# A change to a kernel

A Trainium2 kernel in raw Bass. Each change is traced through the code before it is run; then its result is given, and at the end why.

## The inputs

From the reference program:

~~~python
D_MODEL = 1024
BATCH = 1
SEQ = 256
DEPTH = 2
NORM_EPS = 1e-6
GLA_HEADS = 4
GLA_DV = D_MODEL // 8
GLA_DK = GLA_DV // 2
GLA_LOWRANK = 16
GLA_TAU = 16.0
GLA_CHUNK = 64
NSA_HEADS = 8
NSA_KV_GROUPS = 2
NSA_HEAD_DIM = D_MODEL // 16
CMP_BLOCK = 32
CMP_STRIDE = 16
CMP_HIDDEN = 4 * NSA_HEAD_DIM
SEL_BLOCK = 64
N_SELECT = 8
WINDOW = 512
Q_BLOCK = 128
D_INNER = 2 * D_MODEL
SSM_HEAD_DIM = 64
SSM_HEADS = D_INNER // SSM_HEAD_DIM
SSM_GROUPS = 4
SSM_STATE = 128
CONV_K = 4
SSM_CHUNK = 64
CONV_CH = D_INNER + 2 * SSM_GROUPS * SSM_STATE
FFN_DENSE = ((8 * D_MODEL // 3 + 127) // 128) * 128
N_EXPERTS = 8
TOP_K = 2
FFN_EXPERT = 7 * D_MODEL // 2
N_EVEN = (DEPTH + 1) // 2
N_ODD = DEPTH // 2
HYB_SPLITS = (GLA_HEADS * GLA_DK, GLA_HEADS * GLA_DK, GLA_HEADS * GLA_DV, GLA_LOWRANK, GLA_HEADS * GLA_DV,
              NSA_HEADS * NSA_HEAD_DIM, 6 * NSA_KV_GROUPS * NSA_HEAD_DIM, 3 * NSA_HEADS)
HYB_IN = sum(HYB_SPLITS)
SSM_SPLITS = (D_INNER, CONV_CH, SSM_HEADS)
def setup_inputs(seed=0):
    out = dict(first_inputs(seed))
    for name, value in second_inputs(seed + 1).items():
        if name != "x":
            out[name + "_2"] = value
    return out
def setup_inputs(seed=0):
    import zlib
    import numpy as np
    out = dict(_drawn_inputs(seed))
    spreads = {}
    factors = {'gla_gk_bias': 5.545,
     'nsa_cmp_pe': 5.256,
     'dense_mod_b': 2.887,
     'ssm_conv_b': 4.995,
     'ssm_d': 3.194,
     'moe_mod_b': 2.681,
     'gdn_norm_g_2': 8.0,
     'ffn_conv_b_2': 8.0}
    for name, (base, spread) in spreads.items():
        noise = np.random.default_rng([zlib.crc32(name.encode()), seed]).standard_normal(out[name].shape)
        drawn = base * np.exp(spread * noise) if base else spread * noise
        out[name] = __import__('jax').numpy.asarray(drawn.astype(out[name].dtype))
    for name, factor in factors.items():
        out[name] = (out[name] * factor).astype(out[name].dtype)
    return out
~~~

## The kernel

This version passes the check below. Parts that the changes do not touch are left out, as marked.

~~~python
import numpy as np
import concourse.bass as bass
from concourse import mybir
from concourse.alu_op_type import AluOpType as ALU
from contextlib import ExitStack, contextmanager
F32 = mybir.dt.float32
R32 = mybir.dt.float32r
AF = mybir.ActivationFunctionType
AX = mybir.AxisListType
D = 1024
T = 256
KC = 8
# ... lines 13 to 18 left out
ALPHA = 4.0 ** 0.25
FF = 2816
# ... lines 21 to 74 left out
    def up(self, event=None):
        self.n += self.by
        if event is not None:
            self.book.value[self.name, event] = self.n
        return self.sem, self.by
    def mark(self, event):
        self.book.value[self.name, event] = self.n
    def at(self, event):
        if self.book.counting:
            return self.sem, self.book.value.get((self.name, event), 1)
        return self.sem, self.book.value[self.name, event]
    def now(self):
        return self.sem, self.n
class Done:
    def then_inc(self, *sem):
        return self
DONE = Done()
NOTHING = (None, 0)
# ... lines 93 to 95 left out
    def wait_ge(self, sem, n):
        if n > self.passed.get(sem, 0):
            self.passed[sem] = n
            if self.e:
                self.e.wait_ge(sem, n)
    def matmul(self, o, lhsT, rhs, start=True, stop=True, skip=False):
        return self.e.matmul(o, lhsT, rhs, start=start, stop=stop, skip_group_check=skip) if self.e else DONE
    def transpose(self, o, i, ident):
        n = i.shape[0]
        return self.e.transpose(o, i, ident[0:n, 0:n]) if self.e else DONE
    def activation(self, o, i, f, **kw):
        return self.e.activation(o, i, f, **kw) if self.e else DONE
    def table(self):
        return self.e.preload_act_table_set("natural_log_exp_and_others") if self.e else DONE
    def tensor_tensor(self, o, a, b, op):
        return self.e.tensor_tensor(o, a, b, op) if self.e else DONE
    def tensor_scalar(self, o, a, s1, op0, s2=None, op1=None):
        if not self.e:
            return DONE
        return self.e.tensor_scalar(o, a, s1, None, op0) if op1 is None else self.e.tensor_scalar(o, a, s1, s2, op0, op1)
    def scalar_tensor_tensor(self, o, a, s, b, op0, op1):
        return self.e.scalar_tensor_tensor(o, a, s, b, op0, op1) if self.e else DONE
# ... lines 118 to 120 left out
        return self.e.tensor_reduce(o, i, AX.X, op, negate=negate) if self.e else DONE
# ... lines 122 to 125 left out
    def bn_stats(self, o, i):
        return self.e.bn_stats(o, i) if self.e else DONE
    def bn_aggr(self, o, i):
        return self.e.bn_aggr(o, i) if self.e else DONE
    def memset(self, o, v):
        return self.e.memset(o, v) if self.e else DONE
    def dma_start(self, o, i):
        return self.e.dma_start(o, i) if self.e else DONE
# ... lines 134 to 151 left out
    def __init__(self, i, t, was, signal=None, landed=NOTHING):
        self.i, self.t, self.was, self.landing, self.landed = i, t, was, signal, landed
# ... lines 154 to 158 left out
        self.now = [None] * len(self.tensors)
        self.next = 0
    def take(self, key, i=None):
        if i is None:
            i, self.next = self.next, (self.next + 1) % len(self.tensors)
        was = self.book.left.get((self.name, self.now[i]), NOTHING)
        assert self.book.counting or self.now[i] is None or was is not NOTHING, (self.now[i], key)
        self.now[i] = key
        self.book.place[self.name, key] = i
        return Place(i, self.tensors[i], was, self.landings[i] if self.landings else None)
    def of(self, key):
        i = self.book.place.get((self.name, key), 0) if self.book.counting else self.book.place[self.name, key]
        landed = self.landings[i].at(key) if self.landings else NOTHING
        return Place(i, self.tensors[i], NOTHING, None, landed)
    def leave(self, key, signal):
        self.book.left[self.name, key] = signal.now()
# ... lines 175 to 180 left out
    def take(self, key):
        i = self.numbers[self.k % len(self.numbers)]
        self.k += 1
        return self.ring.take(key, i)
# ... lines 185 to 189 left out
def r128(v):
    return v.rearrange("(r p) -> r p", p=128)
# ... lines 192 to 200 left out
    for _ in gen:
        pass
class Unit:
    def __init__(self, key, of, ks, cs, last, home=None, apart=0):
        self.apart = apart
        self.key, self.of, self.ks, self.cs, self.last, self.home = key, of, ks, cs, last, home
# ... lines 207 to 212 left out
def column_units(key, width, step, start=0, end=None):
    end = end or width
    return [Unit(key, (KC, width), slice(0, KC), slice(x, min(end, x + step)), min(end, x + step) == width) for x in range(start, end, step)]
def row_units(key, width, c0, per, last=True):
# ... lines 217 to 219 left out
class Stage:
    def __init__(self, c, name):
        self.c, self.name = c, name
        self.v, self.a = c.event_signal(name + "_vector"), c.event_signal(name + "_scalar")
        self.t, self.g = c.event_signal(name + "_tensor"), c.event_signal(name + "_gpsimd")
        self.all = (self.v, self.a, self.t, self.g)
        self.result, self.x_event = self, "X"
    def wait_for(self, e, event):
        for s in self.all:
            e.wait_ge(*s.at(event))
class Units:
    def __init__(self, S, name, units, size, stack=None, slots=None, buffers=None, depth=NUNIT):
        c = S.c
        self.depth = depth
        self.on_gpsimd = ()
        self.S, self.name, self.units = S, name, list(units)
# ... lines 236 to 254 left out
    def split_hi(self, e, n):
        u, S = self.units[n], self.S
        s = self.place(u)
        e.wait_ge(*s.landed)
        if n >= self.depth:
            e.wait_ge(*S.t.at((self.name, "used", n - self.depth)))
        e.activation(self.view(self.hi, n), u.raw(s.t), AF.Copy).then_inc(*S.a.up((self.name, "hi", n)))
    def low_signal(self, n):
        return self.S.g if n in self.on_gpsimd else self.S.v
    def split_lo(self, e, n):
        u, S = self.units[n], self.S
        s = self.place(u)
        e.wait_ge(*S.a.at((self.name, "hi", n)))
        e.tensor_tensor(self.view(self.lo, n), u.raw(s.t), self.view(self.hi, n).bitcast(F32), ALU.subtract).then_inc(*self.low_signal(n).up((self.name, "lo", n)))
        if u.last and not u.home:
            self.slots.leave(u.key, self.low_signal(n))
    def parts(self, e, n):
        e.wait_ge(*self.low_signal(n).at((self.name, "lo", n)))
# ... lines 273 to 281 stand in the diff
            m = e.matmul(o, y, hT[:, k, :], False, k == KC - 1)
        return m
    def rows(self, e, n, hT, hTl, o, h):
        hi, lo = self.parts(e, n)
        ks = self.units[n].ks
        hs = slice(h * 128, (h + 1) * 128)
# ... lines 288 to 310 left out
class Kit:
    def __init__(self, nc, io, cn, out):
        self.nc, self.io, self.cn, self.out = nc, io, cn, out
# ... lines 314 to 317 left out
        psum = [self.ctx.enter_context(nc.psum_tensor(f"ps{i}", [128, 512], F32)) for i in range(8)]
        self.psum = self.ring("psum", psum)
        self.banks = self.pool(range(8))
# ... lines 321 to 323 left out
        self.K = {}
        self.X = self.sb("X", [128, 2, D])
        self.xn = self.sb("xn", [128, 2, D])
# ... lines 327 to 334 left out
    def put(self, at, name, shape, dt=F32):
        with self.above(at) as stack:
            return self.sb(name, shape, stack, dt)
    def event_signal(self, name, by=1):
        s = Signal(self.book, self.ctx.enter_context(self.nc.semaphore(name)), name, by)
        self.signals.append(s)
        return s
# ... lines 342 to 350 left out
        self.K[name] = self.sb("k_" + (as_ or name), [128, self.cn[name].shape[1]], stack)
# ... lines 352 to 361 left out
    def load(self, e, key, src, of, pieces=None, slots=None):
# ... lines 363 to 368 left out
    def columns(self, e, key, w, c0, n, slots=None):
        self.load(e, key, w[:, c0:c0 + n].rearrange("(k p) n -> p k n", p=128), (KC, n), slots=slots)
    def rows(self, e, key, w, r0, n, slots=None):
# ... lines 372 to 384 left out
    e.tensor_scalar(c.xn[:, h, :], c.X[:, h, :], c.rst[:, h:h + 1], ALU.mult).then_inc(*S.v.up(("xn", h)))
def turn_tensor(c, e, S, src, ready):
    e.wait_ge(*c.ident_landed.at("ident"))
    for n in range(4):
        h, k0 = n // 2, n % 2 * 4
        ps = c.banks.take((S.name, "turned", n))
        e.wait_ge(*ps.was)
        e.wait_ge(*ready[n * len(ready) // 4])
        for k in range(4):
            m = e.transpose(ps.t[:, k * 128:(k + 1) * 128], src[:, h, (k0 + k) * 128:(k0 + k + 1) * 128], c.K["ident"])
        m.then_inc(*S.t.up(("turned", n)))
def modulated_piece(c, j):
    n, i = j // 2, j % 2
# ... lines 398 to 407 stand in the diff
        ps = c.psum.of((S.name, "turned", n))
        for i in range(2):
            e.tensor_scalar(x[:, i, :], ps.t[:, (i0 + i) * 128:(i0 + i + 1) * 128], s1[:, k + i:k + i + 1], ALU.mult, s2[:, k + i:k + i + 1], ALU.add).then_inc(*S.v.up(("modulated", j)))
    c.psum.leave((S.name, "turned", 2 * h), S.v)
def modulated_low(c, e, S, hT, hTl, h):
    for j in range(4 * h, 4 * h + 4):
# ... lines 414 to 437 stand in the diff
        ps = c.psum.of((S.name, "turned", n))
        e.wait_ge(*S.t.at(("turned", n)))
        e.activation(hT[:, k0:k0 + 4, h * 128:(h + 1) * 128], ps.t[:, :].rearrange("p (a t) -> p a t", t=128), AF.Copy).then_inc(*S.a.up(("HT", n)))
def turned_vector(c, e, S, hT, hTl):
    for n in range(4):
        h, k0 = n // 2, n % 2 * 4
        hs = slice(h * 128, (h + 1) * 128)
        ps = c.psum.of((S.name, "turned", n))
        e.wait_ge(*S.a.at(("HT", n)))
        e.tensor_tensor(hTl[:, k0:k0 + 4, hs], ps.t[:, :].rearrange("p (a t) -> p a t", t=128), hT[:, k0:k0 + 4, hs].bitcast(F32), ALU.subtract).then_inc(*S.v.up(("HT", n)))
        c.psum.leave((S.name, "turned", n), S.v)
def project_tensor(c, e, S, U, hi, lo, first, tiles, ready, banks=None, begin=None, after=None):
    count = len(tiles)
    o = {}
    def one(n, h):
        u_hi, u_lo = U.parts(e, first + n)
        hs = slice(h * 128, (h + 1) * 128)
        for f, g in enumerate(tiles[n]):
# ... lines 456 to 460 left out
            for i in range(2):
                cs = slice(i * 512, (i + 1) * 512)
# ... lines 463 to 466 left out
            for i in range(2):
                cs = slice(i * 512, (i + 1) * 512)
# ... lines 469 to 494 left out
def project_quarters(c, e, S, U, hi, lo, first, tiles, ready, banks=None, begin=None, after=None, hold=2):
    count = len(tiles)
    o = {}
    def one(n, h, i):
        u_hi, u_lo = U.parts(e, first + n)
        hs, cs = slice(h * 128, (h + 1) * 128), slice(i * 512, (i + 1) * 512)
# ... lines 501 to 539 left out
def gated_vector(c, e, S, U, name, then):
# ... lines 541 to 544 left out
    for h in range(2):
        for i in range(2):
            cs = slice(i * 512, (i + 1) * 512)
# ... lines 548 to 554 left out
            e.tensor_tensor(c.X[:, h, cs], c.X[:, h, cs], c.xn[:, h, cs], ALU.add).then_inc(*S.v.up(("X", h)))
    S.v.mark("gated")
def first(c):
    io, K, X, xn = c.io, c.K, c.X, c.xn
    S = c.first = Stage(c, "first")
# ... lines 560 to 562 left out
    parts = {
# ... lines 564 to 571 left out
    for l in range(2):
        parts[f"g{l}"] = [(f"gconv{l}", io["gdn_conv_w_2"][l].rearrange("j (r p) -> (j r) p", p=128))]
# ... lines 574 to 579 stand in the diff
        count[block] = sum(s.shape[0] for _, s in ps)
        cols[block] = c.sb("v_" + block, [128, count[block]])
        at = 0
# ... lines 583 to 595 stand in the diff
    rows = {b: beside[:, 0, i * 128:(i + 1) * 128] for i, b in enumerate(now)}
    rows.update({b: gates[0][:, i * 128:(i + 1) * 128] for i, b in enumerate(later)})
    accs = [gates[1], gates[2]]
    ident_landed, x_landed = c.event_signal("ident_landed", 16), c.event_signal("x_landed", 16)
    const_landed, p3_landed = c.event_signal("const_landed", 16), [c.event_signal(f"p3{i}_landed", 16) for i in range(3)]
    rows_landed = {b: c.event_signal(f"rows_{b}_landed", 16) for b in parts}
    c.ident_landed, c.x_landed, c.const_landed = ident_landed, x_landed, const_landed
    side = c.side = Stage(c, "side")
# ... lines 604 to 619 left out
        at = 0
        for _, s in parts[b]:
# ... lines 622 to 631 left out
        ps = pool.take(("cols", b))
# ... lines 633 to 637 left out
    def turned(e, b):
        ps = c.psum.of(("cols", b))
        e.wait_ge(*S.t.at(("cols", b)))
        e.tensor_copy(cols[b][:, :], ps.t[:, 0:count[b]]).then_inc(*S.v.up(("cols", b)))
        c.psum.leave(("cols", b), S.v)
    def column_sums(e, sig, acc, ready, name, part, pool, ready4=NOTHING):
        ps = pool.take(("mod", name, part))
# ... lines 645 to 654 left out
        ps = c.psum.of(("mod", name, part))
# ... lines 656 to 667 left out
        turn_tensor(c, e, c.hyb, xn, [c.hyb.v.at(("xn", h)) for h in range(2)])
# ... lines 669 to 714 left out
        for name, slot, third, which in SIDE:
# ... lines 716 to 807 left out
    S.sync, S.tensor, S.vector, S.scalar, S.gpsimd = sync, tensor, vector, scalar, gpsimd
    return S
def hybrid(c):
    io, K, X, xn, vec, ones = c.io, c.K, c.X, c.xn, c.vec, c.ones
    F = c.first
    S = c.hyb = Stage(c, "hyb")
# ... lines 814 to 841 left out
    hT, hTl = c.sb("HT0", [128, KC, T], pg, R32), c.sb("HTl0", [128, KC, T], pg, R32)
    units = [Unit("hyb_r", (KC, 528), slice(0, KC), slice(0, 16), False)] + row_units("hyb_r", 528, 16, 2)
    units += column_units("hyb_qk", 512, 128) + row_units("hyb_v", 512, 0, 2) + column_units("hyb_q", 512, 128)
    units += column_units("hyb_c", 256, 128) + column_units("hyb_kv", 256, 128) + column_units("hyb_kw", 280, 128)
    U = Units(S, "in", units, 1024, pg)
# ... lines 847 to 866 left out
    O = Units(S, "out", tile_units(("hyb_out", 0), 4, 1) + tile_units(("hyb_out", 4), 4, 1), 1024,
# ... lines 868 to 912 left out
        ps = bk1.take(("hyb_vb", j))
# ... lines 914 to 919 left out
        ps = c.psum.of(("hyb_vb", j))
# ... lines 921 to 923 left out
    def tile_tensor(e, n):
        c.side_t.step()
        if R <= n < QK or V <= n < Q:
            what = "r" if n < QK else "v"
            n0 = R if n < QK else V
            for h in range(2):
# ... lines 930 to 934 left out
                m = U.rows(e, n, hT, hTl, ps.t[:, :], h)
                m.then_inc(*t.up((what, h)))
            U.used(n)
            return
# ... lines 939 to 945 stand in the diff
            ps = bk1.take(("hyb_pe", j))
            e.wait_ge(*ps.was)
            e.wait_ge(*nsa_landed.at("consts"))
            e.transpose(ps.t[0:64, 0:32], pe_sb[:, j, :], K["ident"]).then_inc(*t.up(("pe", j)))
# ... lines 950 to 970 left out
        ps = c.psum.of(("hyb_tile", n))
# ... lines 972 to 996 left out
        ps = None if R <= n < QK or V <= n < Q else c.psum.of(("hyb_tile", n))
# ... lines 998 to 1200 left out
        for _ in range(3):
# ... lines 1202 to 1210 left out
        ps = bkc.take("nsa_kcT")
# ... lines 1212 to 1219 left out
        ps = bkc.take("nsa_vct")
# ... lines 1221 to 1235 left out
        for _ in range(6):
# ... lines 1237 to 1262 left out
        for _ in range(3):
# ... lines 1264 to 1271 left out
        ps = c.psum.of("nsa_kcT")
# ... lines 1273 to 1279 left out
        ps = c.psum.of("nsa_vct")
# ... lines 1281 to 1304 left out
        ps = bkc.take(("nsa_pc", hf))
# ... lines 1306 to 1309 left out
        ps = bkc.take(("nsa_oc", hf))
# ... lines 1311 to 1317 left out
        for _ in range(2):
# ... lines 1319 to 1321 left out
        for _ in range(2):
# ... lines 1323 to 1353 left out
        ps = c.psum.of(("nsa_pc", hf))
# ... lines 1355 to 1358 left out
        ps = c.psum.of(("nsa_oc", hf))
# ... lines 1360 to 1471 left out
    def mix_scalar(e, ks):
        for k in ks:
            ps = c.psum.of(("hyb_mT", k))
            e.wait_ge(*t.at(("mT", k)))
            e.activation(mh[:, k, :], ps.t[:, 0:256], AF.Copy).then_inc(*a.up(("mh", k)))
    def mix_vector(e, ks):
        for k in ks:
            ps = c.psum.of(("hyb_mT", k))
            e.wait_ge(*a.at(("mh", k)))
            e.tensor_tensor(ml[:, k, :], ps.t[:, 0:256], mh[:, k, :].bitcast(F32), ALU.subtract).then_inc(*v.up(("ml", k)))
# ... lines 1482 to 1492 stand in the diff
        weave(branch_tensor(e, 0), branch_tensor(e, 1), blocks(e, 0, compressed_tensor, blocks_tensor), blocks(e, 1, None, blocks_tensor))
        c.side_banks = bs2
        project_quarters(c, e, S, O, mh, ml, 0, [[k] for k in range(8)], lambda k: v.at(("ml", k)), [[4, 5], [6, 7]],
# ... lines 1496 to 1523 left out
    def vector(e):
        modulated_vector(c, e, S, "hyb", hT, hTl, 0)
        modulated_vector(c, e, S, "hyb", hT, hTl, 1)
        modulated_low(c, e, S, hT, hTl, 0)
        U.split_lo(e, 0)
        modulated_low(c, e, S, hT, hTl, 1)
        U.split_lo(e, 1)
# ... lines 1531 to 1537 stand in the diff
            gla_vector(e, n)
        c.lead("hyb_in")
# ... lines 1540 to 1563 left out
    S.sync, S.tensor, S.vector, S.scalar, S.gpsimd = sync, tensor, vector, scalar, gpsimd
# ... lines 1565 to 1567 left out
    for c0 in range(0, width, 512):
        n = min(512, width - c0)
        for f0 in range(0, n, 256):
# ... lines 1571 to 1574 left out
    for c0 in range(0, width, 512):
# ... lines 1576 to 1586 left out
def dense(c):
    io, X, xn = c.io, c.X, c.xn
    before = c.hyb
    S = c.dense = Stage(c, "dense")
    v, a, t, g = S.v, S.a, S.t, S.g
    hT, hTl_ = c.put(24.5, "HT1", [128, KC, T], R32), c.put(32.5, "HTl1", [128, KC, T], R32)
    sg = [c.put(40.5 + i, f"sg{i}", [128, T]) for i in range(2)]
    hTh, hTl = c.put(42.5, "hTh", [128, 22, T], R32), c.put(64.5, "hTl", [128, 22, T], R32)
    units = pair_units("dense", FF)
    NU = len(units)
    U = Units(S, "w", units + down_units("dense", 22), 2048, buffers=[c.put(at, f"u{n}_dense_w", [128, 3, 2048], R32) for n, at in (("h", 86.5), ("l", 110.5))])
# ... lines 1598 to 1601 left out
    def gpsimd(e):
        before.wait_for(e, "end")
        c.follow(e, "dense")
        S.g.mark("end")
    def tensor(e):
# ... lines 1607 to 1619 stand in the diff
        S.t.mark("end")
    def split_h_scalar(e, i):
        e.wait_ge(*v.at(("gated", i)))
        e.activation(hTh[:, i, :], sg[i % 2][:, :], AF.Copy).then_inc(*a.up(("hTh", i)))
    def split_h_vector(e, i):
        e.wait_ge(*a.at(("hTh", i)))
        e.tensor_tensor(hTl[:, i, :], sg[i % 2][:, :], hTh[:, i, :].bitcast(F32), ALU.subtract).then_inc(*v.up(("hTl", i)))
# ... lines 1627 to 1694 left out
    S.early_vector, S.units, S.down = early_vector, U, NU
    S.sync, S.tensor, S.vector, S.scalar, S.gpsimd = sync, tensor, vector, scalar, gpsimd
    return S
def mamba(c):
    io, K, X, xn, vec, ones, gates = c.io, c.K, c.X, c.xn, c.vec, c.ones, c.gates
    before = c.dense
    S = c.mamba = Stage(c, "ssm")
# ... lines 1702 to 1708 left out
    units = [Unit("ssm_dt", (KC, 32), slice(0, KC), slice(0, 32), True)]
# ... lines 1710 to 1744 left out
    U = Units(S, "w", units + [u for r in range(0, 16, 4) for u in tile_units(("ssm", "down", r), 4, 1)], 1024, depth=DEEP,
              buffers=[c.put(at, f"u{n}_ssm_w", [128, DEEP, 1024], R32) for n, at in (("h", 86.5), ("l", 110.5))])
    EB = [c.put(12.5 + 6 * i, f"eb{i}", [128, 4, 384]) for i in range(2)]
    hT, hTl = c.put(24.5, "HT2", [128, KC, T], R32), c.put(32.5, "HTl2", [128, KC, T], R32)
# ... lines 1749 to 1765 left out
    landed = c.event_signal("ssm_consts_landed", 16)
# ... lines 1767 to 1807 left out
    def row_below(e, j):
# ... lines 1809 to 1811 left out
        for k, hd in heads(j):
            e.tensor_scalar(E[:, k, 256:384], E[:, k, 128:256], cmc[:, 1, hd:hd + 1], ALU.subtract, 0.0, ALU.min).then_inc(*g.up())
        e.wait_ge(*g.now())
        for k, hd in heads(j):
            e.tensor_scalar(E[:, k, 0:256], E[:, k, 0:256], cmc[:, 0, hd:hd + 1], ALU.subtract, 0.0, ALU.min).then_inc(*g.up(("rows", j)))
    def tile_tensor(e, n):
        c.side_t.step()
# ... lines 1819 to 1825 stand in the diff
        o = xT[:, r, :] if r < 16 else BC[:, r - 16, :]
# ... lines 1827 to 1839 left out
        ps = c.psum.of(("ssm", n))
# ... lines 1841 to 1853 left out
        ps = c.psum.of(("ssm", n))
# ... lines 1855 to 1940 left out
    def part_vector(e, what, i):
# ... lines 1942 to 1945 left out
            e.tensor_copy(cmc[:, :, :].rearrange("p a b -> p (a b)"), ps.t[:, 64:128]).then_inc(*v.up("cols"))
# ... lines 1947 to 1989 left out
        if what == "split":
# ... lines 1991 to 1993 left out
            e.tensor_tensor(yl[:, s, :], zs4(i), yh[:, s, :].bitcast(F32), ALU.subtract).then_inc(*v.up(("yl", i)))
    def parts(part, e, n):
        for what in AT.get(n, ()):
            part(e, what[0], what[1] if len(what) > 1 else None)
    def tensor(e):
# ... lines 1999 to 2005 stand in the diff
        project_tensor(c, e, S, U, yh, yl, OUT, [[k] for k in range(16)], lambda k: v.at(("yl", k // 4)), [[0, 1], [2, 3]],
                       None, lambda e, n: parts(part_tensor, e, OUT + n))
        S.t.mark("end")
    def scalar(e):
        e.wait_ge(*before.t.at(("w", "used", len(before.units) - 3)))
# ... lines 2011 to 2052 left out
    S.early_vector, S.units = early_vector, U
    S.sync, S.tensor, S.vector, S.scalar, S.gpsimd = sync, tensor, vector, scalar, gpsimd
    return S
def experts(c):
    io, K, X, xn, ones, gates = c.io, c.K, c.X, c.xn, c.ones, c.gates
    before = c.mamba
    M = c.moe = Stage(c, "moe")
    again = c.again = Stage(c, "again")
    HT = c.put(98.5, "HT3", [128, KC, T])
# ... lines 2062 to 2071 left out
    hTh, hTl = c.put(40.5, "ehTh", [128, 28, 128], R32), c.put(54.5, "ehTl", [128, 28, 128], R32)
# ... lines 2073 to 2092 left out
    U = Units(M, "w", units_of(False), 2048, buffers=[c.put(at, f"u{n}_moe_w", [128, 3, 2048], R32) for n, at in (("h", 16.5), ("l", 74.5))])
# ... lines 2094 to 2098 left out
    def at(n):
        return n // PER, n % PER
# ... lines 2101 to 2406 left out
    def turned_half(e, S, sig, dve):
        e.wait_ge(*c.side.v.at(("mod", "moe", "cols")))
        for n in ((0, 2) if dve else (1, 3)):
            h, k0 = n // 2, n % 2 * 4
            hs = slice(h * 128, (h + 1) * 128)
# ... lines 2412 to 2447 left out
    def vector(e):
# ... lines 2449 to 2465 left out
        for h in range(2):
            e.wait_ge(*again.a.at(("rst", h)))
            e.scalar_tensor_tensor(X[:, h, :], X[:, h, :], c.rst[:, h:h + 1], fn[:, :], ALU.mult, ALU.mult).then_inc(*again.v.up(("X", h)))
# ... lines 2469 to 2471 left out
    return M
# ... lines 2473 to 2479 stand in the diff
        c.st, c.mv = c.put(8, "st", [128, 2, 2, 6]), c.put(8.125, "mv", [128, 2, 2])
        c.rs_, c.ln_eps = c.put(8.1875, "rs_", [128, 2]), c.put(8.25, "lneps", [128, 1])
    else:
        c.layer1 = S
    lnr, st, mv, rs_, ln_eps = c.lnr, c.st, c.mv, c.rs_, c.ln_eps
# ... lines 2485 to 2487 left out
    def at(kb, name, shape, dt=F32):
        return c.put(B + kb, f"{name}{l}", shape, dt)
    hcol, gnr = c.put(8.375 + l / 16, f"hcol{l}", [64, 4]), c.put(8.625, f"gnr{l}", [128, 128])
    FUh, FUl = at(0, "uh_ffn_", [128, 3, 2048], R32), at(24, "ul_ffn_", [128, 3, 2048], R32)
    hF, hFl = at(48, "HTf", [128, KC, T], R32), at(56, "HTlf", [128, KC, T], R32)
# ... lines 2493 to 2495 left out
    hT, hTl = at(48, "HTm", [128, KC, T], R32), at(56, "HTlm", [128, KC, T], R32)
# ... lines 2497 to 2514 left out
    units = [Unit(("ab", l), (KC, 8), slice(0, KC), slice(0, 8), True, None, 32)]
# ... lines 2516 to 2525 left out
    cv_of = {r: cv[k % 3] for k, r in enumerate(convs)}
    U = Units(S, "in", units, 1024, buffers=(Uh, Ul))
    O = Units(S, "out", tile_units(("out", l, 0), 4, 1) + tile_units(("out", l, 4), 4, 1), 1024,
              buffers=[at(kb, f"u{n}_out_", [128, 3, 1024], R32) for n, kb in (("h", 64), ("l", 76))])
# ... lines 2530 to 2536 stand in the diff
        AT.setdefault(n, []).append(what)
    place(1, "ab")
# ... lines 2539 to 2595 left out
        place(27 + i, "out", i)
    LAST = max(AT) + 1
# ... lines 2598 to 2604 stand in the diff
        if l == 0:
            e.wait_ge(*c.again.v.at("end"))
        c.columns(e, ("ab", l), Wl, 1536, 8)
# ... lines 2608 to 2615 left out
    def gpsimd(e):
# ... lines 2617 to 2626 left out
        for n, x in (("reset128", reset), ("perm", perm), ("sin", sin), ("cos", cos), ("levels", levels), ("cmask", cmask)):
            e.dma_start(x[:, :], c.cn[n]).then_inc(*tables_landed.up("tables"))
        e.dma_start(gnr[:, :], io["gdn_norm_g_2"][l].partition_broadcast(128)).then_inc(*tables_landed.up("tables"))
        for n in range(LAST):
            parts(part_gpsimd, e, n)
        S.g.mark("mixer_end")
        e.wait_ge(*v.at(("attended", 1)))
        for i, n in enumerate(("ln1_g_2", "ln1_b_2")):
# ... lines 2635 to 2643 stand in the diff
            e.tensor_tensor(cg[i % 3][:, :], cg[i % 3][:, :], cu[i % 3][:, :], ALU.mult).then_inc(*g.up(("h", i)))
        S.g.mark("end")
        if l == 0:
            c.layer1.early_gpsimd(e)
    def parts(part, e, n):
        for what in AT.get(n, ()):
            part(e, *what)
    def tile_tensor(e, n):
        what, r = tiles[n]
        if what in ("v", "z"):
            for h in range(2):
                ps = c.psum.of(key(what, h)) if r else bx.take(key(what, h))
                e.wait_ge(*ps.was)
                U.rows(e, n, hT, hTl, ps.t[:, :], h).then_inc(*t.up((what, h)))
# ... lines 2658 to 2664 stand in the diff
            U.columns(e, n, hT, hTl, ps.t[:, 0:256]).then_inc(*t.up((what, r)))
        U.used(n)
# ... lines 2667 to 3121 left out
    def mix_vector(e, ks):
        for k in ks:
            ps = c.psum.of(key("mT", k))
            e.wait_ge(*a.at(("mh", k)))
            e.tensor_tensor(ml[:, k, :], ps.t[:, 0:256], mh[:, k, :].bitcast(F32), ALU.subtract).then_inc(*v.up(("ml", k)))
            c.psum.leave(key("mT", k), v)
    def post_scalar(e, which):
        e.table()
        for h in range(2):
            e.wait_ge(*v.at((which, "mv", h)))
# ... lines 3132 to 3137 stand in the diff
            ps = c.psum.of(key(units.name, "sum", h, i))
            e.wait_ge(*t.at((units.name, "sum", h, i)))
            e.scalar_tensor_tensor(xn[:, h, cs], X[:, h, cs], ALPHA, ps.t[:, :], ALU.mult, ALU.add).then_inc(*v.up())
            c.psum.leave(key(units.name, "sum", h, i), v)
            e.wait_ge(*v.now())
            e.bn_stats(st[:, h, i, :], xn[:, h, cs]).then_inc(*v.up())
        e.wait_ge(*v.now())
        e.bn_aggr(mv[:, h, :], st[:, h, :, :].rearrange("p a b -> p (a b)")).then_inc(*v.up((which, "mv", h)))
        e.wait_ge(*v.now())
        e.wait_ge(*landed.at("rows"))
        for i in range(2):
            cs = slice(i * 512, (i + 1) * 512)
            e.scalar_tensor_tensor(xn[:, h, cs], xn[:, h, cs], mv[:, h, 0:1], lnr[:, 0, cs], ALU.subtract, ALU.mult).then_inc(*v.up())
            e.wait_ge(*v.now())
            e.wait_ge(*a.at((which, "rst", h)))
            e.scalar_tensor_tensor(X[:, h, cs], xn[:, h, cs], rs_[:, h:h + 1], lnr[:, 1, cs], ALU.mult, ALU.add).then_inc(*v.up((which, h, i)))
        v.mark((which, h))
    def hidden_split_scalar(e, i):
        e.wait_ge(*g.at(("h", i)))
        e.activation(fTh[:, i, :], cg[i % 3][:, :], AF.Copy).then_inc(*a.up(("fTh", i)))
    def hidden_split_vector(e, i):
        e.wait_ge(*a.at(("fTh", i)))
        e.tensor_tensor(fTl[:, i, :], cg[i % 3][:, :], fTh[:, i, :].bitcast(F32), ALU.subtract).then_inc(*v.up(("fTl", i)))
    def hidden_silu(e, i):
# ... lines 3162 to 3191 stand in the diff
    def early_gpsimd(e):
        if l:
            e.wait_ge(*before.t.at(("ffn", "used", len(before.ffn) - 3)))
# ... lines 3195 to 3212 left out
    def ffn_place_free(e, n):
        e.wait_ge(*t.at(("in", "used", NU - 1)))
        if n == 1:
            e.wait_ge(*t.at(("o", 1)))
        if n == 2:
            e.wait_ge(*v.at(("gdn", 1)))
            e.wait_ge(*g.at(("C", 6, 1)))
# ... lines 3220 to 3226 stand in the diff
            if n < NU:
                tile_scalar(e, n)
            parts(part_scalar, e, n)
# ... lines 3230 to 3248 stand in the diff
            m = n - AHEAD
            if 0 <= m < NF and m % 2:
                for f in range(2):
                    i = m - 1 + f
                    for what, x, k, r in (("cg", cg, m - 1, i), ("cu", cu, m, 22 + i)):
                        ps = c.psum.of(key("ffn", k, f))
                        e.wait_ge(*t.at(("ffn_tile", k, f)))
# ... lines 3256 to 3265 left out
                hidden_split_scalar(e, 21)
        S.a.mark("end")
# ... lines 3268 to 3282 stand in the diff
        O.split_lo(e, 4)
# ... lines 3284 to 3305 stand in the diff
                    i = m - 1 + f
# ... lines 3307 to 3318 left out
                hidden_split_vector(e, 21)
# ... lines 3320 to 3327 stand in the diff
def program(nc, io, cn, out):
    c = Kit(nc, io, cn, out)
    stages = [first(c), hybrid(c), dense(c), mamba(c), experts(c)] + [layer(c, l) for l in range(2)]
    x_out = c.event_signal("out_landed", 16)
    last = stages[-1].result
    def sync(e):
        for s in stages:
# ... lines 3335 to 3341 stand in the diff
        for s in stages:
# ... lines 3343 to 3358 left out
    with c.ctx, nc.Block() as block:
        @block.sync
        def _(e):
            sync(Engine(e))
        @block.tensor
        def _(e):
            tensor(Engine(e))
        @block.vector
        def _(e):
            vector(Engine(e))
        @block.scalar
        def _(e):
            scalar(Engine(e))
        @block.gpsimd
        def _(e):
# ... lines 3374 to 3380 left out
def kernel(**inputs):
# ... lines 3382 to 3385 left out
    for n in NAMES:
        a = np.ascontiguousarray(inputs[n])
        arrays["in_" + n] = a
        io[n] = nc.dram_tensor("in_" + n, a.shape, mybir.dt.float32, kind="ExternalInput").ap()
# ... lines 3390 to 3396 left out
~~~

## The check

Each version is built for the chip and then run in the instruction-level simulator with its race detector on. The run must end, and the outputs must be finite and agree with the reference within bounds. A version can fail by a data race, a semaphore race, a deadlock, NaN or inf, wrong values, a read of memory that it has not written, or a refusal by the build. The simulator fills memory that was never written with NaN and refuses most reads of bytes that still belong to an earlier tile.

## Change 1, to the kernel above

~~~diff
--- before.py
+++ after.py
@@ -273,9 +273,11 @@
         return self.whole(self.hi, n), self.whole(self.lo, n)
     def used(self, n):
         self.S.t.mark((self.name, "used", n))
-    def columns(self, e, n, hT, hTl, o, c0=0, w=128):
+    def columns(self, e, n, hT, hTl, o, c0=0, w=128, ready=None):
         hi, lo = self.parts(e, n)
         for k in range(KC):
+            if ready:
+                e.wait_ge(*ready(k))
             x, y = hi[:, k, c0:c0 + w], lo[:, k, c0:c0 + w]
             e.matmul(o, x, hT[:, k, :], k == 0, False)
             e.matmul(o, x, hTl[:, k, :], False, False)
@@ -398,10 +400,13 @@
     h, k = n // 2, n % 2 * 4 + 2 * i
     x = c.xn[:, h, k * 128:(k + 2) * 128].rearrange("p (a t) -> p a t", t=128)
     return n, 2 * i, k, slice(h * 128, (h + 1) * 128), x
+def columns_ready(c, name):
+    if name in ("dense", "ssm", "moe"):
+        return c.side.v.at(("mod", name, "cols"))
+    return c.first.v.at(("mod", name, "cols") if name == "hyb" else ("cols", "ln"))
 def modulated_vector(c, e, S, name, hT, hTl, h):
     s1, s2 = c.s12[name]
-    side = c.first if name == "hyb" else c.side
-    e.wait_ge(*side.v.at(("mod", name, "cols")))
+    e.wait_ge(*columns_ready(c, name))
     e.wait_ge(*S.t.at(("turned", 2 * h)))
     for j in (4 * h, 4 * h + 1):
         n, i0, k, hs, x = modulated_piece(c, j)
@@ -414,24 +419,24 @@
         _, _, k, hs, x = modulated_piece(c, j)
         e.wait_ge(*S.a.at(("HT", j)))
         e.tensor_tensor(hTl[:, k:k + 2, hs], x, hT[:, k:k + 2, hs].bitcast(F32), ALU.subtract).then_inc(*S.v.up(("HT", j)))
-def modulated_scalar(c, e, S, name, hT, h):
+def modulated_scalar(c, e, S, name, hT, h, own_first=False):
     s1, s2 = c.s12[name]
-    side = c.first if name == "hyb" else c.side
-    e.wait_ge(*side.v.at(("mod", name, "cols")))
+    e.wait_ge(*columns_ready(c, name))
     def high(j):
         n, i0, k, hs, x = modulated_piece(c, j)
         e.wait_ge(*(S.v if n % 2 == 0 else S.a).at(("modulated", j)))
         e.activation(hT[:, k:k + 2, hs], x, AF.Copy).then_inc(*S.a.up(("HT", j)))
     for j in (4 * h + 2, 4 * h + 3):
-        high(j - 2)
+        if not own_first:
+            high(j - 2)
         n, i0, k, hs, x = modulated_piece(c, j)
         ps = c.psum.of((S.name, "turned", n))
         e.wait_ge(*S.t.at(("turned", n)))
         for i in range(2):
             e.activation(x[:, i, :], ps.t[:, (i0 + i) * 128:(i0 + i + 1) * 128], AF.Identity, scale=s1[:, k + i:k + i + 1], bias=s2[:, k + i:k + i + 1]).then_inc(*S.a.up(("modulated", j)))
     c.psum.leave((S.name, "turned", 2 * h + 1), S.a)
-    high(4 * h + 2)
-    high(4 * h + 3)
+    for j in range(4 * h if own_first else 4 * h + 2, 4 * h + 4):
+        high(j)
 def turned_scalar(c, e, S, hT):
     for n in range(4):
         h, k0 = n // 2, n % 2 * 4
@@ -574,6 +579,7 @@
         parts[f"f{l}"] = [(f"fconv{l}", io["ffn_conv_w_2"][l][0:2].rearrange("j (r p) -> (j r) p", p=128))]
         parts[f"h{l}"] = [(f"fconv2{l}", io["ffn_conv_w_2"][l][2:3].rearrange("j (r p) -> (j r) p", p=128)),
                           (f"fconvb{l}", r128(io["ffn_conv_b_2"][l]))]
+    parts["ln"] = [(f"ln{i}_{n}{l}", r128(io[f"ln{i}_{n}_2"][l])) for l in range(2) for i in (1, 2) for n in ("g", "b")]
     vec = c.vec = {}
     cols, count = {}, {}
     for block, ps in parts.items():
@@ -583,13 +589,16 @@
         for name, s in ps:
             vec[name] = cols[block][:, at:at + s.shape[0]]
             at += s.shape[0]
-    now, later = ("c", "a", "m"), ("b", "g0", "f0", "h0", "g1", "f1", "h1")
+    now, later = ("c", "a", "m"), ("b", "g0", "f0", "h0", "g1", "f1", "h1", "ln")
     sc, sc_e = c.sb("sc", [128, KC]), c.sb("sc_e", [128, KC])
     c.ssq, c.rst, c.eps = c.sb("ssq", [128, 2]), c.sb("rst", [128, 2]), c.sb("eps", [128, 1])
     gates = c.gates = [c.put(4 * i, f"gate{i}", [128, D]) for i in range(3)]
     s12 = c.s12 = {}
     for i, n in enumerate(("hyb", "dense", "ssm", "moe")):
         s12[n] = [c.put(12 + i / 16 + j / 32, f"s{j + 1}_{n}", [128, KC]) for j in range(2)]
+    for l in range(2):
+        for i in (1, 2):
+            s12[f"ln{i}{l}"] = [vec[f"ln{i}_{n}{l}"] for n in ("g", "b")]
     macc = c.put(12.5, "macc", [128, D])
     beside = c.put(16.5, "beside", [128, 2, D])
     p3 = c.put(66.5, "p3", [128, 4, D])
@@ -939,7 +948,7 @@
         w = {LR: 16, GT: 24}.get(n, 128)
         ps = bk1.take(("hyb_tile", n))
         e.wait_ge(*ps.was)
-        U.columns(e, n, hT, hTl, ps.t[0:w, 0:256], 0, w).then_inc(*t.up(("tile", n)))
+        U.columns(e, n, hT, hTl, ps.t[0:w, 0:256], 0, w, lambda k: v.at(("HT", 4 + k // 2))).then_inc(*t.up(("tile", n)))
         U.used(n)
         if C <= n < KV0:
             j = n - C
@@ -1482,11 +1491,10 @@
             c.psum.leave(("hyb_mT", k), v)
     def tensor(e):
         c.side_banks = bs
-        e.wait_ge(*v.at(("HT", 7)))
         for n in range(NU + AHEAD):
             if n >= AHEAD:
                 tile_tensor(e, n - AHEAD)
-            if 4 <= n < 11:
+            if 4 <= n < 12:
                 c.vectors_tensor(e, n - 4, bs)
             gla_tensor(e, n)
         S.t.mark("in_end")
@@ -1531,7 +1539,7 @@
         for n in range(AHEAD, NU + AHEAD):
             if n < NU:
                 U.split_lo(e, n)
-            if 4 <= n < 11:
+            if 4 <= n < 12:
                 c.vectors_vector(e, n - 4)
             if n >= AHEAD:
                 tile_vector(e, n - AHEAD)
@@ -1607,13 +1615,12 @@
         c.side_t.until(("dense", ("cols", 0)), ("dense", ("cols", 1)))
         turn_tensor(c, e, S, xn, [v.at(("xn", 0)), v.at(("xn", 1))])
         c.side_t.pace = (4, 5)
-        e.wait_ge(*v.at(("HT", 7)))
         for n in range(NU):
             for f in range(2):
                 c.side_t.step()
                 ps = c.banks.take(("dense", n, f))
                 e.wait_ge(*ps.was)
-                U.columns(e, n, hT, hTl_, ps.t[:, 0:256], f * 128).then_inc(*t.up(("tile", n, f)))
+                U.columns(e, n, hT, hTl_, ps.t[:, 0:256], f * 128, ready=lambda k: v.at(("HT", 4 + k // 2))).then_inc(*t.up(("tile", n, f)))
             U.used(n)
         project_tensor(c, e, S, U, hTh, hTl, NU, [[2 * k, 2 * k + 1] for k in range(11)], lambda k: v.at(("hTl", k)))
         c.side_t.until(("dense", "rows"))
@@ -1819,7 +1826,7 @@
         w = 32 if n == 0 else 128
         ps = bx.take(("ssm", n))
         e.wait_ge(*ps.was)
-        U.columns(e, n, hT, hTl, ps.t[0:w, 0:256], 0, w).then_inc(*t.up(("tile", n)))
+        U.columns(e, n, hT, hTl, ps.t[0:w, 0:256], 0, w, lambda k: v.at(("HT", 4 + k // 2))).then_inc(*t.up(("tile", n)))
         U.used(n)
     def active(e, r):
         e.wait_ge(*v.at(("conv", r)))
@@ -1999,7 +2006,6 @@
         c.side_t.until(("moe", "rows"))
         turn_tensor(c, e, S, xn, [v.at(("xn", 0)), v.at(("xn", 1))])
         c.side_t.pace = (1, 1)
-        e.wait_ge(*v.at(("HT", 7)))
         for n in range(OUT):
             tile_tensor(e, n)
             parts(part_tensor, e, n)
@@ -2473,7 +2479,7 @@
 def layer(c, l):
     io, K, X, xn, ones, vec = c.io, c.K, c.X, c.xn, c.ones, c.vec
     before = c.again if l == 0 else c.layer0
-    S = Stage(c, f"layer{l}")
+    S, F = Stage(c, f"layer{l}"), Stage(c, f"layer{l}_ffn")
     if l == 0:
         c.layer0 = S
         c.lnr = c.put(0, "lnr", [128, 2, D])
@@ -2530,7 +2536,8 @@
     up_units = pair_units(("ffn", l), FF)
     NF = len(up_units)
     FU = Units(S, "ffn", up_units + down_units(("ffn", l), 22), 2048, buffers=(FUh, FUl))
-    FU.on_gpsimd = (0, 1)
+    FU.on_gpsimd = (0,)
+    ROWS = {5 + 2 * h: h for h in range(2)}
     EARLY, OUT_EARLY, FFN_EARLY, LEAD = 2, 3, 3, 2
     AT = {}
     def place(n, *what):
@@ -2598,7 +2605,7 @@
     bx, bsolve, batt = c.pool(range(3)), c.pool(range(3, 6)), c.pool(range(6, 8))
     gcw = vec[f"gconv{l}"]
     w01, w2_, wb = vec[f"fconv{l}"], vec[f"fconv2{l}"], vec[f"fconvb{l}"]
-    columns_landed, tables_landed, rows_landed, rows2_landed = [c.event_signal(f"{n}{l}_landed", 16) for n in ("columns", "tables", "norm1_rows", "norm2_rows")]
+    columns_landed, tables_landed, rows_landed, S.rows2_landed = [c.event_signal(f"{n}{l}_landed", 16) for n in ("columns", "tables", "norm1_rows", "norm2_rows")]
     def key(*what):
         return (S.name,) + what
     def sync(e):
@@ -2635,9 +2642,9 @@
             e.dma_start(lnr[:, i, :], io[n][l].partition_broadcast(128)).then_inc(*rows_landed.up("rows"))
         for n in FU.on_gpsimd:
             FU.split_lo(e, n)
-        e.wait_ge(*v.at(("X", 1)))
+        e.wait_ge(*v.at(("X", "rows", 1)))
         for i, n in enumerate(("ln2_g_2", "ln2_b_2")):
-            e.dma_start(lnr[:, i, :], io[n][l].partition_broadcast(128)).then_inc(*rows2_landed.up("rows"))
+            e.dma_start(lnr[:, i, :], io[n][l].partition_broadcast(128)).then_inc(*S.rows2_landed.up("rows"))
         for i in range(22):
             e.wait_ge(*a.at(("silu", i)))
             e.wait_ge(*v.at(("cu", i)))
@@ -2658,7 +2665,7 @@
         elif what == "ab":
             ps = bx.take(key("ab"))
             e.wait_ge(*ps.was)
-            U.columns(e, n, hT, hTl, ps.t[0:36, 0:256], 0, 36).then_inc(*t.up("ab"))
+            U.columns(e, n, hT, hTl, ps.t[0:36, 0:256], 0, 36, lambda k: v.at(("HT", 4 + k // 2 if l else 2 + k // 4))).then_inc(*t.up("ab"))
         else:
             ps = bx.take(key(what, r))
             e.wait_ge(*ps.was)
@@ -3132,6 +3139,40 @@
             e.activation(rs_[:, h:h + 1], mv[:, h, 1:2], AF.Ln, bias=ln_eps[:, :]).then_inc(*a.up())
             e.wait_ge(*a.now())
             e.activation(rs_[:, h:h + 1], rs_[:, h:h + 1], AF.Exp, scale=-0.5).then_inc(*a.up((which, "rst", h)))
+    def quarter_vector(e, units, h, i):
+        cs = slice(i * 512, (i + 1) * 512)
+        ps = c.psum.of(key(units.name, "sum", h, i))
+        e.wait_ge(*t.at((units.name, "sum", h, i)))
+        e.scalar_tensor_tensor(xn[:, h, cs], X[:, h, cs], ALPHA, ps.t[:, :], ALU.mult, ALU.add).then_inc(*v.up())
+        c.psum.leave(key(units.name, "sum", h, i), v)
+        e.wait_ge(*v.now())
+        e.bn_stats(st[:, h, i, :], xn[:, h, cs]).then_inc(*v.up())
+    def mean_vector(e, which, h):
+        e.wait_ge(*v.now())
+        e.bn_aggr(mv[:, h, :], st[:, h, :, :].rearrange("p a b -> p (a b)")).then_inc(*v.up((which, "mv", h)))
+    def centred_vector(e, which, h):
+        e.wait_ge(*v.now())
+        e.wait_ge(*a.at((which, "rst", h)))
+        e.tensor_scalar(X[:, h, :], xn[:, h, :], mv[:, h, 0:1], ALU.subtract, rs_[:, h:h + 1], ALU.mult).then_inc(*v.up((which, "z", h)))
+    def normed_vector(e, which, units, T_, name, hT, hTl):
+        for h, i in ((0, 0), (0, 1)):
+            quarter_vector(e, units, h, i)
+        mean_vector(e, which, 0)
+        quarter_vector(e, units, 1, 0)
+        centred_vector(e, which, 0)
+        quarter_vector(e, units, 1, 1)
+        mean_vector(e, which, 1)
+        modulated_vector(c, e, T_, name, hT, hTl, 0)
+        centred_vector(e, which, 1)
+        modulated_low(c, e, T_, hT, hTl, 0)
+        modulated_vector(c, e, T_, name, hT, hTl, 1)
+        modulated_low(c, e, T_, hT, hTl, 1)
+    def rows_vector(e, landed, turned, which, h):
+        e.wait_ge(*landed.at("rows"))
+        e.wait_ge(*turned.at(("turned", 2 * h + 1)))
+        e.tensor_tensor(X[:, h, :], X[:, h, :], lnr[:, 0, :], ALU.mult).then_inc(*v.up())
+        e.wait_ge(*v.now())
+        e.tensor_tensor(X[:, h, :], X[:, h, :], lnr[:, 1, :], ALU.add).then_inc(*v.up((which, "rows", h)))
     def post_vector(e, which, units, landed, h):
         for i in range(2):
             cs = slice(i * 512, (i + 1) * 512)
@@ -3162,30 +3203,21 @@
         e.wait_ge(*v.at(("cg", i)))
         e.activation(cg[i % 3][:, :], cg[i % 3][:, :], AF.Silu).then_inc(*a.up(("silu", i)))
     def in_ready(h, i):
-        return before.v.at(("X", h) if l == 0 else ("X2", h, i))
+        return before.v.at(("X", h) if l == 0 else ("X2", "z", h))
     def tensor(e):
         turn_tensor(c, e, S, X, [in_ready(h, i) for h in range(2) for i in range(2)])
-        e.wait_ge(*v.at(("HT", 3)))
         for n in range(LAST):
             if n < NU:
                 tile_tensor(e, n)
             parts(part_tensor, e, n)
         project_quarters(c, e, S, O, mh, ml, 0, [[k] for k in range(8)], lambda k: v.at(("ml", k)), None,
                        lambda e: mix_tensor(e, range(4)), lambda e, n: mix_tensor(e, range(4, 8) if n == 2 else ()))
-        for n in range(4):
-            h, k0 = n // 2, n % 2 * 4
-            ps = c.banks.take(key("turned2", n))
-            e.wait_ge(*ps.was)
-            e.wait_ge(*v.at(("X", h, n % 2)))
-            for k in range(4):
-                m = e.transpose(ps.t[:, k * 128:(k + 1) * 128], X[:, h, (k0 + k) * 128:(k0 + k + 1) * 128], K["ident"])
-            m.then_inc(*t.up(("turned2", n)))
-        e.wait_ge(*v.at(("HT2", 3)))
+        turn_tensor(c, e, F, X, [v.at(("X", "z", h)) for h in range(2)])
         for n in range(NF):
             for f in range(2):
                 ps = c.banks.take(key("ffn", n, f))
                 e.wait_ge(*ps.was)
-                FU.columns(e, n, hF, hFl, ps.t[:, 0:256], f * 128).then_inc(*t.up(("ffn_tile", n, f)))
+                FU.columns(e, n, hF, hFl, ps.t[:, 0:256], f * 128, ready=lambda k: F.v.at(("HT", 4 + k // 2))).then_inc(*t.up(("ffn_tile", n, f)))
             FU.used(n)
         project_quarters(c, e, S, FU, fTh, fTl, NF, [[2 * k, 2 * k + 1] for k in range(11)], lambda k: v.at(("fTl", k)))
         S.t.mark("end")
@@ -3220,7 +3252,8 @@
     def scalar(e):
         if l == 0:
             early_scalar(e)
-        turned_scalar(c, e, S, hT)
+        if l == 0:
+            turned_scalar(c, e, S, hT)
         for n in range(LAST):
             if EARLY <= n + LEAD < NU:
                 U.split_hi(e, n + LEAD)
@@ -3230,19 +3263,19 @@
         mix_scalar(e, range(4))
         O.split_hi(e, 3)
         O.split_hi(e, 4)
+        ffn_place_free(e, 0)
+        FU.split_hi(e, 0)
         mix_scalar(e, range(4, 8))
         for n in range(5, 8):
             O.split_hi(e, n)
-        for n in range(FFN_EARLY):
-            ffn_place_free(e, n)
-            FU.split_hi(e, n)
+        ffn_place_free(e, 1)
+        FU.split_hi(e, 1)
         e.wait_ge(*c.layer0.g.at("ln_eps"))
         post_scalar(e, "X")
-        for n in range(4):
-            h, k0 = n // 2, n % 2 * 4
-            ps = c.psum.of(key("turned2", n))
-            e.wait_ge(*t.at(("turned2", n)))
-            e.activation(hF[:, k0:k0 + 4, h * 128:(h + 1) * 128], ps.t[:, :].rearrange("p (a t) -> p a t", t=128), AF.Copy).then_inc(*a.up(("HT2", n)))
+        for h in range(2):
+            modulated_scalar(c, e, F, f"ln1{l}", hF, h, True)
+        ffn_place_free(e, 2)
+        FU.split_hi(e, 2)
         for n in range(FFN_EARLY, len(FU) + AHEAD):
             if n < len(FU):
                 FU.split_hi(e, n)
@@ -3268,15 +3301,21 @@
         if l == 0:
             c.layer1.early_scalar(e)
         post_scalar(e, "X2")
+        if l == 0:
+            for h in range(2):
+                modulated_scalar(c, e, c.layer1, "ln20", c.layer1.hT, h, True)
     def vector(e):
         if l == 0:
             early_vector(e)
-        turned_vector(c, e, S, hT, hTl)
+        if l == 0:
+            turned_vector(c, e, S, hT, hTl)
         for n in range(LAST):
             if EARLY <= n + LEAD < NU:
                 U.split_lo(e, n + LEAD)
             if n < NU:
                 tile_vector(e, n)
+            if l and n in (1, 2):
+                rows_vector(e, before.rows2_landed, t, "before", n - 1)
             parts(part_vector, e, n)
         mix_vector(e, range(4))
         O.split_lo(e, 3)
@@ -3284,22 +3323,16 @@
         mix_vector(e, range(4, 8))
         for n in range(5, 8):
             O.split_lo(e, n)
-        for h in range(2):
-            post_vector(e, "X", O, rows_landed, h)
-        for n in range(4):
-            h, k0 = n // 2, n % 2 * 4
-            hs = slice(h * 128, (h + 1) * 128)
-            ps = c.psum.of(key("turned2", n))
-            e.wait_ge(*a.at(("HT2", n)))
-            e.tensor_tensor(hFl[:, k0:k0 + 4, hs], ps.t[:, :].rearrange("p (a t) -> p a t", t=128), hF[:, k0:k0 + 4, hs].bitcast(F32), ALU.subtract).then_inc(*v.up(("HT2", n)))
-            c.psum.leave(key("turned2", n), v)
+        normed_vector(e, "X", O, F, f"ln1{l}", hF, hFl)
         for n in FU.on_gpsimd:
             e.wait_ge(*g.at(("ffn", "lo", n)))
-        for n in range(2, FFN_EARLY):
+        for n in range(1, FFN_EARLY):
             FU.split_lo(e, n)
         for n in range(FFN_EARLY, len(FU) + AHEAD):
             if n < len(FU):
                 FU.split_lo(e, n)
+            if n in ROWS:
+                rows_vector(e, rows_landed, F.t, "X", ROWS[n])
             m = n - AHEAD
             if 0 <= m < NF and m % 2:
                 for f in range(2):
@@ -3320,8 +3353,11 @@
         S.v.mark("end")
         if l == 0:
             c.layer1.early_vector(e)
+            normed_vector(e, "X2", FU, c.layer1, "ln20", c.layer1.hT, c.layer1.hTl)
+            return
         for h in range(2):
-            post_vector(e, "X2", FU, rows2_landed, h)
+            post_vector(e, "X2", FU, S.rows2_landed, h)
+    S.hT, S.hTl = hT, hTl
     S.x_event, S.ffn, S.early_vector, S.early_scalar, S.early_gpsimd = "X2", FU, early_vector, early_scalar, early_gpsimd
     S.sync, S.tensor, S.vector, S.scalar, S.gpsimd = sync, tensor, vector, scalar, gpsimd
     return S
@@ -3335,7 +3371,7 @@
             s.sync(e)
         for h in range(2):
             e.wait_ge(*last.v.at((last.x_event, h)))
-        e.dma_start(out[0].rearrange("(h p) d -> p h d", p=128), c.X[:, :, :]).then_inc(*x_out.up("out"))
+            e.dma_start(out[0][h * 128:(h + 1) * 128, :], c.X[:, h, :]).then_inc(*x_out.up("out"))
         e.wait_ge(*x_out.at("out"))
     def tensor(e):
         c.side_t = Stepper(lambda me: c.side_tensor(e, me))
~~~

### Trace

1. Hunks in order.
 - `Units.columns` gains `ready`, a wait before each k.
 - `columns_ready` picks the semaphore for scale columns. `modulated_scalar` gains `own_first`.
 - `parts["ln"]` is a new block of 8 vectors. `later` grows to 8 names and `s12` gains four `ln` entries.
 - hyb: per-k waits replace `HT 7`, and the vector-block loops run to `n < 12`.
 - dense and ssm: per-k waits replace `HT 7`.
 - layer: new Stage `F`. `FU.on_gpsimd` becomes `(0,)`, and `ROWS = {5: 0, 7: 1}`.
 - gpsimd now waits for `("X", "rows", 1)` before reloading `lnr`.
 - New helpers are `quarter_vector`, `mean_vector`, `centred_vector`, `normed_vector` and `rows_vector`. The "turned2" blocks go, and the FU splits move.
 - Layer 1's `hT` is filled by layer 0's tail. The output DMA is split by h.

2. Is the `ln` block shaped and placed legally? Each `r128` of a 1024 vector is 8 rows, and 2 layers x 2 norms x 2 names gives 64 rows, at most 128. `later` index 7 uses `gates[0][:, 896:1024]`, the last 128 of 1024 columns. The loops `4 <= n < 12` reach indices 0..7, so `("cols", "ln")` is raised on `first.v`, the semaphore `columns_ready` names. Whether the writer of `gates[0]` waits for this last block is in lines left out.

3. Do the per-k waits cover all the data? Piece j=4+k//2 is half h=1, columns k and k+1 for even k, k-1 and k for odd k. `modulated_low` raises HT 0..7 in order, so k=0 waits for HT 4, which implies HT 0..3, and k=7 waits for HT 7. For layer 0's "ab", k//4 gives HT 2 or 3 from `turned_vector`, where n=2 covers h=1, k 0..3, and n=0 is earlier. Later units run after unit 0 on the same queue. The high parts precede the low parts through `S.a HT j`. These waits cover the reads.

4. `own_first`: scalar issues modulated 2 and 3, then high 0..3. High 0 and 1 wait for `S.v modulated`, raised by `modulated_vector` before `modulated_low(0)`. High 2 and 3 wait for `S.a`. All four HT values are still raised, and the bank of turned 2h+1 is left after its last read. No cycle arises here.

5. `normed_vector` order: quarters (0,0) and (0,1), mean 0, quarter (1,0), centred 0, quarter (1,1), mean 1, modulated 0, centred 1, low 0. Centred 0 needs `rst 0`, which scalar computes from `mv 0`. Modulated 0 needs turned 0, which needs z 0. Centred 1 needs `rst 1`, which needs `mv 1`, issued earlier. Scalar finishes both rst values before `modulated_scalar(0)`. Scalar overwrites `xn[:, h, 512:1024]` only after turned 2h+1, which follows z h, the completion of the read of `xn`. The pointer scalars `mv` and `rs_` are fp32 SBUF columns, as `tensor_scalar` permits. This chain advances.

6. FU splits: unit 0 goes low on gpsimd, units 1 and 2 on vector through `range(1, FFN_EARLY)`. Scalar issues hi 0, 1 and 2 before the main loop. Hi 0 now comes before `mix_scalar(4..7)`. The number of load slots and what once lay under place 0 are left out, so nothing is claimed there.

7. Who applies the layer's gain and bias rows, and who waits? In vector's FFN loop:
 `if n in ROWS: rows_vector(e, rows_landed, F.t, "X", ROWS[n])`
 `("X", "rows", 0)` is raised at n=5 and `("X", "rows", 1)` at n=7. On gpsimd the order is `FU.split_lo(0)`, then `e.wait_ge(*v.at(("X", "rows", 1)))`, then two DMAs, and then `for i in range(22)` with the product `cg*cu` that raises `g ("h", i)`. So no `h` is raised, not even `("h", 0)`, until vector has reached n=7. Does vector need an `h` before n=7?

8. The value of AHEAD is needed. The hyb vector function splits units 0 and 1 and then goes straight to `for n in range(AHEAD, NU + AHEAD)` with `U.split_lo(e, n)`. Every unit must be split, so AHEAD is 2. The FFN loop starting at FFN_EARLY=3 agrees, since its first m is 1, the first odd one.

9. Loop by hand, with m=n-2 and `i = m - 1 + f`.
 - n=3: m=1, i=0 and 1, using cg[0] and cg[1].
 - n=4: m even, no tiles.
 - n=5: rows for h=0, then m=3, i=2 and 3, using cg[2] and cg[0].
 - n=6: no tiles.
 - n=7: rows for h=1, then m=5, i=4 and 5.
 So hidden tiles 0..3 must be handled by vector before it raises `("X", "rows", 1)`.

10. Can tile 3 be handled? `hidden_silu`, the gpsimd product and both splits all use `cg[i % 3]`, so tile 3 reuses the bytes of tile 0. Tile 0 in cg[0] is still wanted by the gpsimd product, by `hidden_split_scalar(0)`, which waits for `g.at(("h", 0))`, and by `hidden_split_vector(0)`, which waits for `a.at(("fTh", 0))`. Whichever of scalar or vector first fills cg[0] for i=3, those readers must come first. Vector must therefore have issued `hidden_split_vector(0)` before its part of tile 3, at n=5 at the latest. The trailing `hidden_split_vector(e, 21)` fits a lag of one tile, which would put the stop already at n=3. The exact lines are left out, but three buffers allow no lag that reaches n=7.

11. The cycle: vector, at n=3 or n=5, waits for `fTh 0`. Scalar's `fTh 0` waits for `g ("h", 0)`. Gpsimd waits for `v ("X", "rows", 1)`. Vector raises that only at n=7, later on its own queue. The Trainium skill describes VectorE and ScalarE as strict FIFO, so vector cannot overtake its stalled instruction, and the count for that event is higher than anything raised before. Before the change gpsimd waited for `("X", 1)`, raised by `post_vector` ahead of the whole FFN loop, so no cycle existed.

12. Could an unordered schedule escape it? The wait values are fixed by event name, and no other engine raises `v`. If the stale cg[0] were overwritten instead of waited for, the old kernel would have raced, and it passed. The stall is on every schedule.

13. Remaining places. Layer 1's `rows_vector(..., "before", n - 1)` at n=1 and 2 waits for its own turned 1 and 3, already needed for HT. `rows2_landed` is raised by layer 0's gpsimd. The split output DMA raises `x_out` twice, and `at("out")` holds the final count. Stage `F` adds four semaphores per layer; the total cannot be formed.

14. Weighing: arithmetic and ordering of the new normalisation hold. The certain fault is the gpsimd wait for the h=1 row update, placed ahead of the products that vector needs before it can reach that update. The forecast is a deadlock in layer 0's FFN, before any output is written.

Verdict before the run: it deadlocks (chance of passing: 6 in 100).

### Result

The version deadlocked.

~~~text
DeadlockException: Deadlock detected!
simulate(): machine quiescent with 64 timeline(s) still parked — deadlock:
  core 0 I-16155: parked on SemWait { wait: SyncWait { sync_type: semaphore, id: 171, ant_name: Some("layer0_vector"), wait_mode: sem_ge_imm, wait_value: Some(244), wait_reg: None }, receive_overhead_ns: 29 }
  core 0 
~~~

## Trying a fix

Steps 7 to 11 found the cycle. The printed waiter needs `layer0_vector` at 244, so Vector had stopped short of that count. The printed code cannot confirm that count, or the other 63 parked timelines, since the message is cut. The wait and reload must follow the products.

~~~diff
--- before.py
+++ after.py
@@ -2643,11 +2643,11 @@
         for n in FU.on_gpsimd:
             FU.split_lo(e, n)
-        e.wait_ge(*v.at(("X", "rows", 1)))
-        for i, n in enumerate(("ln2_g_2", "ln2_b_2")):
-            e.dma_start(lnr[:, i, :], io[n][l].partition_broadcast(128)).then_inc(*S.rows2_landed.up("rows"))
         for i in range(22):
             e.wait_ge(*a.at(("silu", i)))
             e.wait_ge(*v.at(("cu", i)))
             e.tensor_tensor(cg[i % 3][:, :], cg[i % 3][:, :], cu[i % 3][:, :], ALU.mult).then_inc(*g.up(("h", i)))
+        e.wait_ge(*v.at(("X", "rows", 1)))
+        for i, n in enumerate(("ln2_g_2", "ln2_b_2")):
+            e.dma_start(lnr[:, i, :], io[n][l].partition_broadcast(128)).then_inc(*S.rows2_landed.up("rows"))
         S.g.mark("end")
         if l == 0:
~~~

Every product can now run before gpsimd waits for `rows 1`, and vector reaches that update at n=7 without needing this reload. The wait still protects `lnr`; its next readers wait for `rows2_landed`, in layer 1 or in `post_vector`. Layer 1 runs the same code. The patch adds no semaphore or space. The remaining risk is a race or wrong value elsewhere in the large change, above all the earlier `FU.split_hi(e, 0)`. Chance of passing: 80 in 100.

The patched version passed the check.

The pass confirms that moving the wait and both `lnr` loads together ends the stall; the patched version was not run on a chip. It adds more order than needed. The try's "must follow the products" is too wide: at most `h` 0 to 3 can be needed before n = 7. The reload is now ordered after the products of tiles 4 to 21 as well, which the cycle does not call for. The rest of the change stays.

## Why change 1 failed

The rule comes from the code: an engine may wait for an event only behind whatever the raising engine needs before it. Here the raiser is Vector. Pool issues `FU.split_lo` for unit 0 ahead of the moved wait; what Vector can need from the code behind that wait before its second row update, directly or through Scalar, is the products of the tiles handled at n = 3 and n = 5. Before the change Pool waited for `("X", 1)`, which `post_vector` raised ahead of the whole FFN loop, so that order protected the products.

A chip would hang too (not run): the waits are circular, and the queues of the three engines in the cycle, Vector, Scalar and Pool, are strict FIFO.

The trace in hindsight. The cause was reached, and steps 7 to 11 decided it. Step 10 inferred the place of Vector's split from the three buffers and the trailing call for tile 21, because the loop body is left out; the result bears out the stall but not whether it falls at n = 3 or 5.

Steps 2, 6 and 13 left points open that rest on unprinted lines. The patched version passes with those parts unchanged, which settles them for the simulator.

To carry over. When an engine's wait is moved to a later event of another engine, list everything the waiting engine issues after it and check that the other engine needs none of that before raising the event, directly or through a third engine, counting the trips that a small ring of buffers allows.
